# A change to a kernel

A Trainium2 kernel in raw Bass. Each change is traced through the code before it is run; then its result is given, and at the end why.

## The inputs

From the reference program:

~~~python
D_MODEL = 1024
BATCH = 1
SEQ = 512
DEPTH = 2
CHUNK = 64
MEM_LEN = 256
EPS = 1e-6
NEG_INF = -1e30
A_Q_HEADS = 8
A_KV_HEADS = 2
A_HEAD_DIM = 64
A_WINDOW = 128
A_WIN_CHUNKS = A_WINDOW // CHUNK
A_WIDTH = A_Q_HEADS * A_HEAD_DIM
B_HEADS = 4
B_KEY_DIM = 128
B_VAL_DIM = 128
B_WIDTH = B_HEADS * B_VAL_DIM
ROT_BASE = 10000.0
C_WIDTH = D_MODEL
C_CONV = 3
X_HEADS = 4
X_HEAD_DIM = D_MODEL // X_HEADS
EVEN_SPLITS = (A_WIDTH,
               A_KV_HEADS * A_HEAD_DIM,
               A_KV_HEADS * A_HEAD_DIM,
               A_WIDTH,
               B_HEADS * B_KEY_DIM,
               B_HEADS * B_KEY_DIM,
               B_WIDTH,
               B_WIDTH)
EVEN_IN = sum(EVEN_SPLITS)
EVEN_SPLIT_POINTS = tuple(int(p) for p in np.cumsum(EVEN_SPLITS)[:-1])
MIX_WIDTH = A_WIDTH + B_WIDTH
ODD_IN = 4 * C_WIDTH
N_EVEN = (DEPTH + 1) // 2
N_ODD = DEPTH // 2
DEPTH_2 = 1
POOL_WINDOWS = (2, 4, 8, 16)
POOL_GROUPS = 4
POOL_GROUP_DIM = D_MODEL // 8
MLA_HEADS = 8
def setup_inputs(seed=0):
    out = dict(first_inputs(seed))
    for name, value in second_inputs(seed + 1).items():
        if name != "x":
            out[name + "_2"] = value
    return out
def setup_inputs(seed=0):
    import zlib
    import numpy as np
    out = dict(_drawn_inputs(seed))
    spreads = {}
    factors = {'e_norm': 3.01,
     'e_sink': 64.0,
     'o_norm': 2.917,
     'o_conv_b': 3.846,
     'c_norm': 8.0,
     'c_mem_norm': 8.0,
     'gate_b_2': 6.28,
     'q_norm_g_2': 5.214,
     'kv_norm_g_2': 5.827,
     'mem_norm_g_2': 8.0,
     'b_router_group_2': 64.0,
     'b_router_expert_2': 31.384,
     'pool_scale_2': 8.0,
     'ffn_norm_g_2': 4.813}
    for name, (base, spread) in spreads.items():
        noise = np.random.default_rng([zlib.crc32(name.encode()), seed]).standard_normal(out[name].shape)
        drawn = base * np.exp(spread * noise) if base else spread * noise
        out[name] = __import__('jax').numpy.asarray(drawn.astype(out[name].dtype))
    for name, factor in factors.items():
        out[name] = (out[name] * factor).astype(out[name].dtype)
    return out
~~~

## The kernel

This version passes the check below. Parts that the changes do not touch are left out, as marked.

~~~python
from contextlib import ExitStack
import numpy as np
import concourse.bass as bass
from concourse import mybir
F32 = mybir.dt.float32
F32R = mybir.dt.float32r
I32 = mybir.dt.int32
ALU = mybir.AluOpType
ACT = mybir.ActivationFunctionType
AX = mybir.AxisListType
P = 128
T = 512
TT = T // P
D = 1024
KT = D // P
MEM = 256
MT = MEM // P
EPS = 1e-6
NEG = -1e30
BLOCKS = 8
RING = 3
# ... lines 22 to 27 stand in the diff
                  ("conv_w0", 8), ("conv_w1", 8), ("conv_w2", 8), ("conv_b", 8), ("final1", 8), ("mix", 8),
                  ("gate_b0", 8), ("gate_b1", 8), ("gate_b2", 8), ("q_norm", 3), ("kv_norm", 2),
                  ("pool_scale", 4), ("m2_norm", 8), ("ffn", 8), ("final2", 8), ("sink", 8), ("inv2", 1), ("sign2", 1)):
    VECTORS[_name] = (_at, _n)
    _at += _n
N_VECTORS = _at
STREAM = [
    ("e_aq", 4, 4, "each"), ("e_ak", 1, 1, "each"), ("e_bq", 4, 4, "each"), ("e_bk", 4, 4, "each"),
    ("e_av", 1, 1, "each"), ("e_bv", 4, 4, "last"),
    ("e_ag", 4, 4, "each"), ("e_bg", 4, 4, "each"), ("e_out", 8, 8, "each"),
    ("k0", 8, 8, "each"), ("v0a", 4, 2, "last"), ("v0b", 4, 2, "last"), ("q0", 8, 8, "each"),
    ("o0", 8, 8, "each"),
    ("conv", 32, 32, "each"), ("o_out", 8, 8, "each"),
    ("k1", 8, 8, "each"), ("v1a", 4, 2, "last"), ("v1b", 4, 2, "last"), ("q1", 8, 8, "each"),
    ("o1", 8, 8, "each"),
    ("qd", 3, 3, "each"), ("kvd", 2, 2, "each"), ("kr", 2, 2, "each"),
    ("uv0", 1, 4, "each"), ("uk0", 1, 4, "each"), ("uq0", 3, 8, "last"),
    ("uv1", 1, 4, "each"), ("uk1", 1, 4, "each"), ("uq1", 3, 8, "last"),
    ("br_mla", 16, 16, "each"),
    ("pool", 4, 4, "each"), ("pool_w", 1, 4, "each"), ("g_pool", 12, 16, "each"),
    ("k2", 4, 4, "each"), ("v2", 4, 2, "last"), ("xq", 4, 4, "each"), ("g_mem", 12, 16, "each"),
# ... lines 49 to 61 left out
        else:
            _used += 1
            RELEASE.append(("used", _used))
    _u += _n
    _a += _accs
# ... lines 67 to 73 stand in the diff
            return ctx.enter_context(nc.sbuf_tensor(name, shape, dt))
        def sem(name):
            return ctx.enter_context(nc.semaphore(name))
        w_ring = sb("w_ring", [P, RING, D])
        hi_ring = sb("hi_ring", [P, RING, D], F32R)
        lo_ring = sb("lo_ring", [P, RING, D], F32R)
        X = sb("X", [P, KT, T])
        xa_hi = sb("xa_hi", [P, KT, T], F32R)
        xa_lo = sb("xa_lo", [P, KT, T], F32R)
        yb_hi = sb("yb_hi", [P, KT, T], F32R)
# ... lines 84 to 86 left out
        U = sb("U", [P, KT, T])
        arena = sb("arena", [P, 11264])
        sumsq = sb("sumsq", [P, T])
        RB = sb("RB", [P, T])
        RBm = sb("RBm", [P, MEM])
        sq = sb("sq", [P, 2, T])
        ident = sb("ident", [P, P])
        ones = sb("ones", [P, P])
# ... lines 95 to 108 left out
        G = ps("G", [P, BANKS, T])
        S = ps("S", [P, 2, T])
        TR = ps("TR", [P, T])
        O = ps("O", [P, T])
        def V(name, j):
            return vec[:, VECTORS[name][0] + j:VECTORS[name][0] + j + 1]
        def A(lo, *shape):
            n = int(np.prod(shape))
            v = arena[:, lo:lo + n]
            if len(shape) == 2:
                v = v.rearrange("p (a b) -> p a b", a=shape[0])
            return v
# ... lines 121 to 126 left out
        low = sem("unit_low")
# ... lines 128 to 151 left out
        dve_order = sem("dve_order")
# ... lines 153 to 166 left out
        rope_f = sem("rope_arg")
        rope_s = sem("rope_sine")
        rt_land = sem("router_landed")
        h2_ready = sem("h2_ready")
        rt_full = sem("router_full")
# ... lines 172 to 188 stand in the diff
                 ("c1", KT, T, 1), ("f1", KT, T, 0), ("mix", KT, T, 1), ("qd", 3, T, 1), ("kvd", 2, T, 1),
                 ("m2", KT, MEM, 1), ("ffn", KT, T, 0), ("f2", KT, T, 0)]
        NB = {}
        tiles = splits = 0
        for i, (name, n, w, split) in enumerate(NORMS):
            NB[name] = (i, tiles, splits, n, w, split)
# ... lines 195 to 228 left out
        xk, xv = A(0, KT, MEM), A(2048, 2, D)
        xP, xPT = A(4096, 2, T), [A(5120, 4, T), A(7168, 4, T)]
        c_gb, c_gc, c_u, c_z, c_cv = A(0, T), A(512, T), A(1024, T), A(1536, T + 2), A(2560, T)
        c_gl, c_gs, c_y32 = A(3072, 2, T), A(4096, 2, T), A(5120, 2, T)
        RBq, RBk = A(0, T), A(512, T)
        krope = A(1024, 2, T)
        cos2, sin2 = A(2048, T), A(2560, T)
        cosq, sinq = A(3072, T), A(3584, T)
        maskc = A(4096, P)
        qrope = A(4992, 2, T)
        vh = A(6016, 4, T)
        mP, mPT = A(8064, 2, T), A(9088, 4, T)
        qn, kn = U[:, 0:4, :], U[:, 4:8, :]
        b_gl, b_gs, b_tmp = A(8064, 2, T), A(9088, 2, T), A(10112, T)
        pu, pa, pb_ = A(0, T + 16), A(528, T + 16), A(1056, T + 16)
        edge = A(1600, 4, 16)
        p_y32 = A(1664, 2, T)
        m2raw, q2 = A(0, KT, MEM), A(0, 4, T)
        k2t, v2t = A(2048, 4, MEM), A(3072, 2, T)
        P2, PT2 = A(4096, 2, T), [A(5120, 4, T), A(5120, 4, T)]
        rw = A(0, KT, 36)
        r_b, r_iota = A(288, 36), A(324, 32)
# ... lines 251 to 264 stand in the diff
            sp.dma_start(vec[:, :], vectors).then_inc(boot, 16)
            sp.dma_start(ident[:, :], ident_in).then_inc(boot, 16)
            sp.dma_start(X[:, :, :], x_in).then_inc(x_land, 16)
            sp.dma_start(cosT, tables[0]).then_inc(boot, 16)
            sp.dma_start(sinT, tables[1]).then_inc(boot, 16)
            sp.dma_start(RBm[:, :], window).then_inc(boot, 16)
            for n in range(RING):
                sp.dma_start(w_ring[:, n, :], stream[n]).then_inc(landed[n], 16)
            with sp.Fori(1, UNITS_PADDED // RING) as r:
                for s in range(RING):
                    sp.wait_ge(low, r * RING + (s + 1 - RING))
                    sp.dma_start(w_ring[:, s, :],
                                 stream[bass.ds(r * RING + s, 1)].rearrange("a p n -> (a p) n")
# ... lines 278 to 308 stand in the diff
            sp.wait_ge(stored, 16 * KT)
        @block.gpsimd
        def _(pool):
            nc.gpsimd.memset(ones[:, :], 1.0).then_inc(consts, 1)
            nc.gpsimd.memset(eps[:, :], EPS).then_inc(consts, 1)
            def lows(first, last):
                with pool.Fori(first // RING, last // RING) as r:
                    for s in range(RING):
                        pool.wait_ge(high, r * RING + (s + 1))
                        nc.gpsimd.tensor_tensor(lo_ring[:, s, :], w_ring[:, s, :], hi_ring[:, s, :],
                                                ALU.subtract).then_inc(low, 1)
            lows(0, UNITS_PADDED)
        @block.scalar
        def _(act):
            act.wait_ge(consts, 2)
            act.wait_ge(boot, 80)
            state = {"high": 0}
            def highs_through(n):
                while state["high"] <= min(n, UNITS_PADDED - 1):
                    m = state["high"]
                    act.wait_ge(landed[m % RING], 16 * (m // RING + 1))
                    if m >= RING:
                        kind, value = RELEASE[m - RING]
                        act.wait_ge(full if kind == "full" else used, value)
                    nc.scalar.activation(hi_ring[:, m % RING, :], w_ring[:, m % RING, :], ACT.Copy).then_inc(high, 1)
# ... lines 334 to 336 left out
            def norm_tile(name, f, src, gain, dst, ready):
                i, base, sbase, n, w, split = NB[name]
                act.wait_ge(*ready)
                if base + f >= 2:
                    act.wait_ge(ssq, base + f - 1)
                if f == 0 and i > 0:
                    act.wait_ge(bc_full, i)
                nc.scalar.activation(sq[:, (base + f) % 2, 0:w], src, ACT.Square).then_inc(xsq, 1)
                if split:
                    nc.scalar.activation(dst, src, ACT.Identity, scale=gain).then_inc(xhi, 1)
            def norm_root(name, width):
                i, _, _, n, w, _ = NB[name]
                act.wait_ge(col_full, i + 1)
                nc.scalar.activation(root[:, 0:w // P], O[:, 0:w // P], ACT.Sqrt, bias=eps[:, :],
                                     scale=1.0 / width).then_inc(col_root, 1)
# ... lines 352 to 363 left out
            def copy_t(u, dst, width, shape=None):
# ... lines 365 to 368 left out
                nc.scalar.activation(dst, src, ACT.Copy).then_inc(pt_ready, 1)
            def high_of(ready, src, dst):
                act.wait_ge(*ready)
                nc.scalar.activation(dst, src, ACT.Copy).then_inc(y_high, 1)
# ... lines 373 to 400 left out
            for h in range(4):
# ... lines 402 to 404 left out
                nc.scalar.activation(sq[:, 0, :], O[:, :], ACT.Square).then_inc(rsq, 1)
# ... lines 406 to 408 left out
                nc.scalar.activation(ret_root, TR[:, :], ACT.Sqrt, bias=eps[:, :], scale=1.0 / P).then_inc(rroot, 1)
                high_of((y_ready, YB["ret"] + h + 1), e_y32[:, h % 2, :], yb_hi[:, 4 + h, :])
            def mem_norm(name, raw, landed_sem, gain):
                for f in range(KT):
                    norm_tile(name, f, raw[:, f, :], V(gain, f), mem_hi[:, f, :], (landed_sem, 16))
# ... lines 414 to 455 left out
            act.dma_start(cosq.bitcast(I32), positions).then_inc(pos_land, 16)
# ... lines 457 to 521 left out
            for u in range(8):
                if u + 1 < 8:
                    one2(u + 1)
                hp, t = divmod(u, TT)
                copy_t(base + u, PT2[0][:, :, t * P:(t + 1) * P], T, True)
                if t == TT - 1:
                    for e in range(2):
                        j = 2 * hp + e
                        high_of((o_full, OB["x2"] + j + 1), O[:, :], yb_hi[:, j, :])
            branch("g_mem", GB["mem"], "gate_b2")
            act.dma_start(rw, router_w).then_inc(rt_land, 16)
            act.dma_start(r_b, router_b).then_inc(rt_land, 16)
            act.dma_start(r_iota, iota_in).then_inc(rt_land, 16)
# ... lines 535 to 540 stand in the diff
                act.wait_ge(rt_d, i + 1)
                if i == 0:
# ... lines 543 to 555 stand in the diff
            dve.wait_ge(consts, 2)
            dve.wait_ge(boot, 80)
            state = {"n": 0}
            def note(ins):
                ins.then_inc(dve_order, 1)
                state["n"] += 1
            def settle():
                dve.wait_ge(dve_order, state["n"])
            def do(ins):
                note(ins)
                settle()
            def norm_tile(name, f, src, gain, hi, lo):
                i, base, sbase, n, w, split = NB[name]
                if split:
                    dve.wait_ge(xhi, sbase + f + 1)
                    nc.vector.scalar_tensor_tensor(lo, src, gain, hi, ALU.mult, ALU.subtract).then_inc(xlo, 1)
                dve.wait_ge(xsq, base + f + 1)
                if f == 0:
                    if i:
                        dve.wait_ge(col_full, i)
                    nc.vector.tensor_copy(sumsq[:, 0:w], sq[:, (base + f) % 2, 0:w]).then_inc(ssq, 1)
                else:
                    dve.wait_ge(ssq, base + f)
                    nc.vector.tensor_tensor(sumsq[:, 0:w], sumsq[:, 0:w], sq[:, (base + f) % 2, 0:w],
                                            ALU.add).then_inc(ssq, 1)
            def norm_cols(name, dst):
                i, _, _, n, w, _ = NB[name]
# ... lines 583 to 590 left out
            def norm_bc(name, dst):
                i, _, _, n, w, _ = NB[name]
                dve.wait_ge(bc_full, i + 1)
                nc.vector.tensor_copy(dst[:, 0:w], TR[:, 0:w]).then_inc(rb_ready, 1)
# ... lines 595 to 600 left out
            def scaled(a, dst, by, w=T):
                take(a)
                nc.vector.tensor_tensor(dst, G[:, a % BANKS, 0:w], by, ALU.mult).then_inc(evac, 1)
            def by_token(a, dst, col):
                take(a)
                nc.vector.tensor_scalar(dst, G[:, a % BANKS, 0:T], col, None, ALU.mult).then_inc(evac, 1)
            def rotate_pair(a, heads, cos, sin):
# ... lines 608 to 614 left out
                for e in range(2):
                    r = slice(64 * e, 64 * e + 64)
                    note(nc.vector.tensor_tensor(heads[0:64, e, :], rot4[r, 0, :], rot4[r, 1, :], ALU.subtract))
                    ins = nc.vector.tensor_tensor(heads[64:P, e, :], rot4[r, 2, :], rot4[r, 3, :], ALU.add)
# ... lines 619 to 628 left out
            def maxima(u, heads, width, scale, mask=None, mask_at=0, sink=None):
                dve.wait_ge(s_full, u + 1)
                s = S[:, u % 2, 0:heads * width].rearrange("p (h w) -> p h w", h=heads)
                if mask is not None:
                    for h in range(heads):
                        part = S[:, u % 2, h * width + mask_at:(h + 1) * width]
# ... lines 635 to 640 left out
                else:
# ... lines 642 to 644 left out
                    nc.vector.tensor_tensor(snk[:, u % 2, 0:heads], sink, mx[:, u % 2, 0:heads],
                                            ALU.subtract).then_inc(s_max, 1)
                    settle()
            def normalise(u, heads, width, probs, sink=False):
# ... lines 649 to 653 left out
                for h in range(heads):
                    part = probs[:, u % 2, h * width:(h + 1) * width]
# ... lines 656 to 660 left out
            def low_of(src, hi, lo, signal):
                yl["high"] += 1
                dve.wait_ge(y_high, yl["high"])
                nc.vector.tensor_tensor(lo, src, hi, ALU.subtract).then_inc(signal, 1)
# ... lines 665 to 677 left out
            nc.vector.tensor_tensor(ak[64:P, 1, :], G[64:P, a % BANKS, :], RB[64:P, :], ALU.mult).then_inc(evac, 1)
# ... lines 679 to 735 left out
            def residual(stage, norm, gain):
                for f in range(KT):
                    a = ACC0[stage] + f
                    take(a)
                    nc.vector.tensor_tensor(X[:, f, :], X[:, f, :], G[:, a % BANKS, :], ALU.add).then_inc(evac, 1)
# ... lines 741 to 811 left out
            for dst, quarter in ((cos2, 0.25), (sin2, 0.0)):
# ... lines 813 to 819 left out
                nc.vector.tensor_scalar(dst, dst, -float(np.float32(np.pi)), None, ALU.max).then_inc(rope_f, 1)
# ... lines 821 to 842 left out
            for half in range(2):
# ... lines 844 to 851 left out
                for e in range(2):
                    a = ACC0[f"uq{half}"] + 4 + 2 * e
                    take(a + 1)
                    nc.vector.tensor_tensor(sq[:, 0, :], G[:, a % BANKS, :], cosq, ALU.mult).then_inc(evac, 1)
                    do(nc.vector.tensor_tensor(sq[:, 1, :], G[:, (a + 1) % BANKS, :], sinq, ALU.mult))
                    dve.wait_ge(evac, a + 1)
                    nc.vector.tensor_tensor(qrope[:, e, :], sq[:, 0, :], sq[:, 1, :], ALU.add).then_inc(evac, 1)
# ... lines 859 to 882 left out
            for g in range(4):
# ... lines 884 to 896 left out
                nc.vector.tensor_tensor(y[:, 0:16], y[:, 0:16], pu[:, 16:32], ALU.subtract).then_inc(y_ready, 1)
# ... lines 898 to 904 left out
            def branch(stage, g0, last=False):
                for f in range(0, KT, 2):
# ... lines 907 to 909 left out
                    for e in range(2):
# ... lines 911 to 915 left out
                        ins = nc.vector.tensor_tensor(U[:, f + e, :], U[:, f + e, :], b_tmp, ALU.add)
# ... lines 917 to 928 left out
            for j in range(4):
                scaled(ACC0["xq"] + j, q2[:, j, :], RB[:, :])
# ... lines 931 to 934 left out
            for u in range(8):
# ... lines 936 to 938 left out
                if u % TT == TT - 1:
                    for e in range(2):
                        j = u // TT * 2 + e
                        low_of(O[:, :], yb_hi[:, j, :], yb_lo[:, j, :], o_free)
            branch("g_mem", GB["mem"], last=True)
            for f in range(KT):
                low_of(U[:, f, :], xa_hi[:, f, :], xa_lo[:, f, :], y_low)
            residual("w_out", "ffn", None)
            norm_end("ffn", rc, RB)
# ... lines 948 to 953 stand in the diff
                note(nc.vector.tensor_tensor(r_lg[:, t, :], S[:, 0, t * 36:(t + 1) * 36], r_b, ALU.add))
            settle()
            lg, le = r_lg[:, :, 0:GROUPS], r_lg[:, :, GROUPS:36]
            def spread(v, n):
                return v.unsqueeze(2).broadcast_to([P, TT, n])
            def first_of(logits, top, n, scratch, index, onehot):
                do(nc.vector.tensor_reduce(top, logits, AX.X, ALU.max))
                do(nc.vector.tensor_tensor(scratch, logits, spread(top, n), ALU.is_equal))
                do(nc.vector.tensor_scalar(scratch, scratch, -64.0, 64.0, ALU.mult, ALU.add))
                iota = r_iota[:, 0:n].unsqueeze(1).broadcast_to([P, TT, n])
                do(nc.vector.tensor_tensor(scratch, scratch, iota, ALU.add))
                do(nc.vector.tensor_reduce(index, scratch, AX.X, ALU.min))
                do(nc.vector.tensor_tensor(onehot, iota, spread(index, n), ALU.is_equal))
            goh = r_t[1][:, :, 0:GROUPS]
            first_of(lg, r_s[0], GROUPS, r_t[2][:, :, 0:GROUPS], r_s[1], goh)
            nc.vector.tensor_tensor(r_t[0][:, :, 0:GROUPS], lg, spread(r_s[0], GROUPS), ALU.subtract).then_inc(rt_d, 1)
            dve.wait_ge(rt_e, 1)
            do(nc.vector.tensor_reduce(r_s[2], r_t[0][:, :, 0:GROUPS], AX.X, ALU.add))
            do(nc.vector.reciprocal(r_s[3], r_s[2]))
            do(nc.vector.tensor_scalar(goh, goh, -NEG, NEG, ALU.mult, ALU.add))
            for t in range(TT):
                note(nc.vector.tensor_tensor(r_t[3][:, t, :].rearrange("p (g e) -> p g e", g=GROUPS),
                                             le[:, t, :].rearrange("p (g e) -> p g e", g=GROUPS),
                                             goh[:, t, :].unsqueeze(2).broadcast_to([P, GROUPS, EPG]), ALU.add))
            settle()
            first_of(r_t[3], r_s[4], EXPERTS, r_t[2], r_s[5], r_t[4])
# ... lines 980 to 985 stand in the diff
            do(nc.vector.tensor_tensor(r_s[12], r_s[11], r_s[3], ALU.mult))
# ... lines 987 to 1008 stand in the diff
            for f in range(KT):
                nc.vector.scalar_tensor_tensor(U[:, f, :], X[:, f, :], V("final2", f), RB[:, :], ALU.mult,
                                               ALU.mult).then_inc(fin, 1)
        @block.tensor
        def _(pe):
            pe.wait_ge(consts, 2)
            pe.wait_ge(boot, 80)
            def mm(*args, **kw):
                return nc.tensor.matmul(*args, **kw)
            def three(out_ap, n, cols, hi, lo, first, last, weights_move=False):
                wh, wl = hi_ring[:, n % RING, cols], lo_ring[:, n % RING, cols]
                for i, (w, x) in enumerate(((wh, hi), (wh, lo), (wl, hi))):
                    a, b = (x, w) if weights_move else (w, x)
                    ins = mm(out_ap, a, b, start=first and i == 0, stop=last and i == 2)
                return ins
            def bank_free(a):
                if a >= BANKS:
                    pe.wait_ge(evac, a - BANKS + 1)
            def unit_ready(n):
                pe.wait_ge(low, n + 1)
            def tile(name, i, hi, lo, w=T, acc=None, k0=0, k=KT, part=0, ready=None):
# ... lines 1030 to 1033 left out
                for kk in range(k):
                    if ready:
                        pe.wait_ge(*ready(kk))
# ... lines 1037 to 1040 left out
            def wide(name, units, tiles, hi, lo, k0=0, k=KT):
# ... lines 1042 to 1045 left out
                for i in range(units):
                    n = UNIT0[name] + i
                    unit_ready(n)
                    for t in range(tiles):
                        for q in range(per):
                            kk = i * per + q
# ... lines 1052 to 1058 left out
            def norm_cols(name):
                i, base, _, n, w, _ = NB[name]
# ... lines 1061 to 1064 left out
            def norm_bc(name):
                i, _, _, _, w, _ = NB[name]
                pe.wait_ge(diag, i + 1)
                mm(TR[:, 0:w], ones[:, :], sq[:, 0, 0:w], start=True, stop=True).then_inc(bc_full, 1)
# ... lines 1069 to 1140 left out
            for h in range(4):
# ... lines 1142 to 1161 left out
                mm(TR[:, :], ones[:, :], sq[:, 0, :], start=True, stop=True).then_inc(rsum, 1)
            norm("m0")
            def project(stage, hi, lo, base=None, sems=None):
                for f in range(KT):
                    tile(stage, f, hi, lo, ready=(lambda kk: (sems, base + kk + 1)) if f == 0 else None)
            project("e_out", yb_hi, yb_lo, YL["swa"], y_low)
            def cross(i, norm_name):
# ... lines 1169 to 1179 left out
                pe.wait_ge(rb_ready, NB[norm_name][0] + 1)
# ... lines 1181 to 1234 left out
            pe.wait_ge(rb_ready, NB["kvd"][0] + 1)
            for half in range(2):
# ... lines 1237 to 1253 left out
                pe.wait_ge(evac, ACC0[f"uq{half}"] + 8)
                def scores(u):
# ... lines 1256 to 1261 left out
                    mm(s, qrope[:, hh // 2, q], krope[:, hh % 2, 0:w], start=False, stop=True).then_inc(s_full, 1)
# ... lines 1263 to 1300 left out
            pe.wait_ge(rb_ready, NB["m2"][0] + 1)
# ... lines 1302 to 1311 left out
            for u in range(8):
# ... lines 1313 to 1315 left out
                hp, t = divmod(u, TT)
                if t == TT - 1:
                    pe.wait_ge(pt_ready, base + u + 1)
                    for h in range(2):
# ... lines 1320 to 1322 left out
                        for m in range(MT):
                            ins = mm(O[:, :], v2t[:, m, j * P:(j + 1) * P], PT2[0][:, 2 * h + m, :],
                                     start=m == 0, stop=m == MT - 1)
                        ins.then_inc(o_full, 1)
            branch("g_mem", 0, lambda kk: (o_free, 24 + kk + 1))
            project("w_out", xa_hi, xa_lo, YL["merged"], y_low)
            norm("ffn")
            pe.wait_ge(rt_land, 48)
            for t in range(TT):
                for kk in range(KT):
                    pe.wait_ge(h2_ready, kk + 1)
# ... lines 1334 to 1365 stand in the diff
    return w.reshape(k, P, w.shape[1]).transpose(1, 0, 2).reshape(P, k * w.shape[1])
def units(w, n=P):
    return [blocks(w[:, c:c + n])[:, i:i + D] for c in range(0, w.shape[1], n)
            for i in range(0, w.shape[0] // P * n, D)]
def lay_out_stream(i):
# ... lines 1371 to 1374 left out
    def paired(w):
        return w.reshape(D, 2, 4, 64).transpose(0, 2, 1, 3).reshape(D, 512)
    def halves(w):
        return w.reshape(D, 2, 2, 2, 64).transpose(0, 1, 3, 2, 4).reshape(D, 512)
# ... lines 1379 to 1383 left out
    ya = w_out[0:512].reshape(2, 4, 64, D).transpose(1, 0, 2, 3).reshape(512, D)
# ... lines 1385 to 1398 left out
    for half in range(2):
# ... lines 1400 to 1445 left out
    return np.concatenate(parts, axis=1)
def shape_tables():
# ... lines 1448 to 1459 left out
    causal = np.where(np.arange(P)[None, :] <= np.arange(P)[:, None], 0.0, NEG)
    w = 2 ** (np.arange(4)[:, None] + 1)
    edge = np.broadcast_to(1.0 / np.minimum(np.arange(16)[None, :] + 1, w), (P, 4, 16))
    f = np.float32
    return rotary, decay.astype(f), window.astype(f), causal.astype(f), np.ascontiguousarray(edge, dtype=f)
def kernel(**inputs):
# ... lines 1466 to 1472 left out
    router_b = np.concatenate([i["b_router_group_2"][0], i["b_router_expert_2"][0]])
    gu = np.concatenate([i["w_gate_e_2"][0], i["w_up_e_2"][0]], axis=2)
    arrays = {
        "stream": lay_out_stream(i),
        "x_in": feature_major(i["x"][0]), "mem_in": feature_major(i["mem"][0]),
        "mem2_in": feature_major(i["mem_2"][0]), "vectors": lay_out_vectors(i),
        "rotary": rotary, "decay": decay, "window": window, "causal": causal, "edge": edge,
        "positions": np.broadcast_to(i["positions_2"].astype(np.int32), (P, T)),
# ... lines 1481 to 1486 stand in the diff
    arrays = {k: np.ascontiguousarray(v) for k, v in arrays.items()}
# ... lines 1488 to 1498 stand in the diff
~~~

## The check

Each version is built for the chip and then run in the instruction-level simulator with its race detector on. The run must end, and the outputs must be finite and agree with the reference within bounds. A version can fail by a data race, a semaphore race, a deadlock, NaN or inf, wrong values, a read of memory that it has not written, or a refusal by the build. The simulator fills memory that was never written with NaN and refuses most reads of bytes that still belong to an earlier tile.

## Change 1, to the kernel above

~~~diff
--- before.py
+++ after.py
@@ -22,6 +22,9 @@
 BANKS = 4
 EXPERTS, GROUPS, FFN = 32, 4, 256
 EPG = EXPERTS // GROUPS
+SLOTS = 64
+PAIRS = EXPERTS // 2
+ROUNDS = T // SLOTS
 VECTORS = {}
 _at = 0
 for _name, _n in (("e_norm", 8), ("c_norm0", 8), ("c_norm1", 8), ("m_norm0", 8), ("m_norm1", 8), ("o_norm", 8),
@@ -67,7 +70,7 @@
 UNITS = _u
 UNITS_PADDED = -(-UNITS // RING) * RING
 def build(nc, stream, x_in, mem_in, mem2_in, vectors, tables, decay, window, causal, pool_edge, positions, ident_in,
-          router_w, router_b, iota_in, w_gu, w_dn, weights_dram, out):
+          router_w, router_b, iota_in, slot_in, before_in, w_gu, w_dn, out):
     ctx = ExitStack()
     with ctx:
         def sb(name, shape, dt=F32):
@@ -172,17 +175,34 @@
         rt_d = sem("router_arg")
         rt_e = sem("router_exp")
         rt_w = sem("router_weights")
-        wt_full = sem("weights_t_full")
-        wt_sb = sem("weights_t")
-        wt_out = sem("weights_stored")
+        tm_full = sem("by_token_full")
+        tm_hi = sem("by_token_high")
+        tm_lo = sem("by_token_low")
+        rk_land = sem("rank_tables_landed")
+        m_ready = sem("assigned_ready")
+        rk_full = sem("rank_full")
+        flag = sem("overflow_known")
         ex_gu = [sem(f"expert_gu{i}") for i in range(2)]
-        ex_d = sem("expert_down")
-        ex_w = [sem(f"expert_w{i}") for i in range(2)]
-        eh_full = sem("expert_h_full")
+        ex_dn = [sem(f"expert_down{i}") for i in range(2)]
+        sel_done = sem("select_ready")
+        ws_full = sem("slot_weight_full")
+        ws_ready = sem("slot_weight_ready")
+        ws_half = sem("slot_weight_half")
+        slots_up = sem("slots_moved")
+        ga_full = sem("gathered")
+        xg_a = sem("gathered_copied_a")
+        xg_d = sem("gathered_copied_d")
+        st_full = sem("select_t_full")
+        st_ready = sem("select_t_ready")
+        gu_full = sem("gate_up_full")
         eh_silu = sem("expert_silu")
-        eh_act = sem("expert_act")
-        ey_full = sem("expert_y_full")
-        ey_add = sem("expert_y_added")
+        a_ready = sem("hidden_ready")
+        dn_full = sem("down_full")
+        ys_h = sem("result_high")
+        ys_l = sem("result_low")
+        sc_full = sem("scattered")
+        x_add = sem("moe_added")
+        moe_end = sem("moe_end")
         fin = sem("final_tiles")
         stored = sem("out_stored")
         NORMS = [("e", KT, T, 1), ("m0", KT, MEM, 1), ("c0", KT, T, 1), ("o", KT, T, 1), ("m1", KT, MEM, 1),
@@ -251,14 +271,23 @@
         r_lg = A(356, 4, 36)
         r_t = [A(512 + 128 * i, 4, 32) for i in range(8)]
         r_s = [A(1536 + 4 * i, 4) for i in range(16)]
-        wct = A(1664, T)
         gu_w = [A(4096, KT, 512), A(0, KT, 512)]
-        dn_w = A(8192, 2, D)
-        ex_a = A(10240, 2, T)
-        def xsilu(j):
-            return RB[:, :] if j == 0 else sumsq[:, :]
-        def ybank(f):
-            return (S[:, 0, :], S[:, 1, :], TR[:, :], O[:, :])[f % 4]
+        dn_w = [A(8192, 2, D), w_ring[:, 0:2, :]]
+        rank, wc = A(10240, 4, EXPERTS), A(10368, 4, EXPERTS)
+        slot_id = A(10496, P)
+        before = A(10624, P)
+        wslot = A(10752, 2)
+        count_max, overflow = A(10756, 1), A(10757, 1).bitcast(I32)
+        counts = A(10760, EXPERTS)
+        tok_hi = xa_hi[:, :, :].rearrange("p (t a) c -> p t (a c)", t=TT)
+        tok_lo = xa_lo[:, :, :].rearrange("p (t a) c -> p t (a c)", t=TT)
+        sel = [yb_hi[:, i, :].rearrange("p (t s) -> p t s", t=TT) for i in range(2)]
+        sel_t = [yb_hi[:, 2 + i, :] for i in range(2)]
+        ys_hi = yb_hi[:, 4:6, :]
+        ys_lo = yb_hi[:, 6:8, :]
+        xg = U[:, 0:2, :].rearrange("p a (b c) -> p (a b) c", c=P)
+        hid = U[:, 2, :].rearrange("p (j e s) -> p j e s", j=2, e=2)
+        silu_g = RB[:, 0:2 * P]
         block = ctx.enter_context(nc.Block())
         @block.sync
         def _(sp):
@@ -278,31 +307,26 @@
                                  ).then_inc(landed[s], 16)
             sp.wait_ge(evac, ACC0["g_mem"] + 16)
             sp.dma_start(gu_w[0], w_gu[0]).then_inc(ex_gu[0], 16)
-            sp.dma_start(dn_w, w_dn[0]).then_inc(ex_d, 16)
-            sp.wait_ge(wt_sb, 1)
-            sp.dma_start(weights_dram, wct[0:EXPERTS, :]).then_inc(wt_out, 16)
-            sp.wait_ge(wt_out, 16)
+            sp.dma_start(dn_w[0], w_dn[0]).then_inc(ex_dn[0], 16)
+            sp.wait_ge(low, UNITS_PADDED)
+            sp.dma_start(dn_w[1], w_dn[1]).then_inc(ex_dn[1], 16)
+            sp.wait_ge(flag, 1)
             sp.dma_start(gu_w[1], w_gu[1]).then_inc(ex_gu[1], 16)
-            for s in range(2):
-                sp.dma_start(sq[:, s, :], weights_dram[s:s + 1, :].broadcast_to([P, T])).then_inc(ex_w[s], 16)
-            def next_gu(r, s):
-                sp.wait_ge(eh_full, r * 4 + (2 * s - 2))
-                sp.dma_start(gu_w[s], w_gu[bass.ds(r * 2 + s, 1)].rearrange("a p k n -> (a p) k n")
-                             ).then_inc(ex_gu[s], 16)
-                sp.wait_ge(eh_act, r * 4 + (2 * s - 2))
-                sp.dma_start(sq[:, s, :], weights_dram[bass.ds(r * 2 + s, 1), :].broadcast_to([P, T])
-                             ).then_inc(ex_w[s], 16)
-            def next_dn(r, s):
-                sp.wait_ge(ey_full, r * 16 + 8 * s)
-                sp.dma_start(dn_w, w_dn[bass.ds(r * 2 + s, 1)].rearrange("a p k n -> (a p) k n")
-                             ).then_inc(ex_d, 16)
-            sp.wait_ge(ey_full, KT)
-            sp.dma_start(dn_w, w_dn[1]).then_inc(ex_d, 16)
-            with sp.Fori(1, EXPERTS // 2) as r:
-                next_gu(r, 0)
-                next_dn(r, 0)
-                next_gu(r, 1)
-                next_dn(r, 1)
+            def pair_loads(it, r):
+                for e in range(2):
+                    sp.wait_ge(gu_full, it * 2 + (e - 1))
+                    sp.dma_start(gu_w[e], w_gu[bass.ds(r * 2 + e, 1)].rearrange("a p k n -> (a p) k n")
+                                 ).then_inc(ex_gu[e], 16)
+                sp.wait_ge(dn_full, it * 2)
+                for e in range(2):
+                    sp.dma_start(dn_w[e], w_dn[bass.ds(r * 2 + e, 1)].rearrange("a p k n -> (a p) k n")
+                                 ).then_inc(ex_dn[e], 16)
+            with sp.Fori(1, PAIRS) as r:
+                pair_loads(r, r)
+            with sp.If(sp.value_load(overflow[0:1, 0:1]) > 0):
+                with sp.Fori(1, ROUNDS) as rd:
+                    with sp.Fori(0, PAIRS) as r:
+                        pair_loads(rd * PAIRS + r, r)
             for f in range(KT):
                 sp.wait_ge(fin, f + 1)
                 sp.dma_start(out[:, f, :], U[:, f, :]).then_inc(stored, 16)
@@ -535,6 +559,8 @@
             act.wait_ge(full, ACC0["g_mem"] + 16)
             for f in range(KT):
                 high_of((y_ready, YB["merged"] + f + 1), U[:, f, :], xa_hi[:, f, :])
+            act.dma_start(slot_id, slot_in).then_inc(rk_land, 16)
+            act.dma_start(before, before_in).then_inc(rk_land, 16)
             residual("w_out", "ffn", None)
             norm_root("ffn", D)
             for i, (dst, src) in enumerate(((r_s[1], None), (r_s[9], r_s[8]))):
@@ -543,13 +569,41 @@
                     nc.scalar.activation(r_t[0][:, :, 0:4], r_t[0][:, :, 0:4], ACT.Exp).then_inc(rt_e, 1)
                 else:
                     nc.scalar.activation(dst, src, ACT.Exp).then_inc(rt_e, 1)
-            with act.Fori(0, EXPERTS) as e:
-                for j in range(2):
-                    act.wait_ge(eh_full, e * 2 + (j + 1))
-                    nc.scalar.activation(xsilu(j), G[:, 2 * j, :], ACT.Silu).then_inc(eh_silu, 1)
+            for i in range(2 * TT):
+                act.wait_ge(tm_full, i + 1)
+                t, c = divmod(i, 2)
+                nc.scalar.activation(tok_hi[:, t, c * T:(c + 1) * T], G[:, i % BANKS, :], ACT.Copy).then_inc(tm_hi, 1)
+            def take_tokens(it, b):
+                act.wait_ge(ga_full, it * 2 + 1)
+                nc.scalar.activation(xg[:, 0:4, :], G[:, 0, :].rearrange("p (a b) -> p a b", b=P),
+                                     ACT.Copy).then_inc(xg_a, 1)
+                act.wait_ge(st_full, it + 1)
+                nc.scalar.activation(sel_t[b], TR[:, :], ACT.Copy).then_inc(st_ready, 1)
+            def pair(it, b, more=True):
+                act.wait_ge(gu_full, it * 2 + 2)
+                nc.scalar.activation(silu_g, O[:, 0:2 * P], ACT.Silu).then_inc(eh_silu, 1)
+                act.wait_ge(ws_ready, it + 1)
+                for c in range(2):
+                    act.wait_ge(dn_full, it * 2 + (c + 1))
+                    nc.scalar.activation(ys_hi[:, c, :], G[:, 2 + c, :], ACT.Copy,
+                                         scale=wslot[:, b:b + 1]).then_inc(ys_h, 1)
+                if more:
+                    take_tokens(it + 1, 1 - b)
+            def round_of(rd):
+                first = rd * PAIRS
+                take_tokens(first, 0)
+                pair(first, 0)
+                with act.Fori(0, PAIRS // 2 - 1) as r:
+                    for half in range(2):
+                        pair(r * 2 + (first + (1 + half)), 1 - half)
+                pair(first + (PAIRS - 1), 1, more=False)
+            round_of(0)
+            act.wait_ge(flag, 1)
+            with act.If(act.value_load(overflow[0:1, 0:1]) > 0):
+                with act.Fori(1, ROUNDS) as rd:
+                    round_of(rd)
             for f in range(KT):
-                i, base, _, _, w, _ = NB["f2"]
-                norm_tile("f2", f, X[:, f, :], None, None, (ey_add, EXPERTS * KT))
+                norm_tile("f2", f, X[:, f, :], None, None, (moe_end, 1))
             norm_root("f2", D)
         @block.vector
         def _(dve):
@@ -948,6 +1002,11 @@
             for f in range(KT):
                 nc.vector.scalar_tensor_tensor(U[:, f, :], X[:, f, :], V("ffn", f), RB[:, :], ALU.mult,
                                                ALU.mult).then_inc(h2_ready, 1)
+            for i in range(2 * TT):
+                dve.wait_ge(tm_hi, i + 1)
+                t, c = divmod(i, 2)
+                nc.vector.tensor_tensor(tok_lo[:, t, c * T:(c + 1) * T], G[:, i % BANKS, :],
+                                        tok_hi[:, t, c * T:(c + 1) * T], ALU.subtract).then_inc(tm_lo, 1)
             dve.wait_ge(rt_land, 48)
             dve.wait_ge(rt_full, 1)
             for t in range(TT):
@@ -980,6 +1039,14 @@
             do(nc.vector.scalar_tensor_tensor(r_t[3], r_t[4], 2 * NEG, r_t[3], ALU.mult, ALU.add))
             first_of(r_t[3], r_s[6], EXPERTS, r_t[2], r_s[7], r_t[5])
             nc.vector.tensor_tensor(r_s[8], r_s[6], r_s[4], ALU.subtract).then_inc(rt_d, 1)
+            nc.vector.tensor_tensor(r_t[6], r_t[4], r_t[5], ALU.add).then_inc(m_ready, 1)
+            dve.wait_ge(m_ready, 1)
+            dve.wait_ge(rk_full, 1)
+            do(nc.vector.scalar_tensor_tensor(rank, S[:, 1, 0:P].rearrange("p (t e) -> p t e", t=TT), 1.0, r_t[6],
+                                              ALU.add, ALU.mult))
+            note(nc.vector.tensor_scalar(rank, rank, -1.0, None, ALU.add))
+            do(nc.vector.tensor_reduce(count_max, S[:, 1, P:P + EXPERTS], AX.X, ALU.max))
+            do(nc.vector.tensor_scalar(overflow, count_max, SLOTS + 0.5, None, ALU.is_gt))
             dve.wait_ge(rt_e, 2)
             do(nc.vector.tensor_scalar(r_s[10], r_s[9], 1.0, None, ALU.add))
             do(nc.vector.reciprocal(r_s[11], r_s[10]))
@@ -987,22 +1054,67 @@
             do(nc.vector.tensor_tensor(r_s[13], r_s[12], r_s[9], ALU.mult))
             do(nc.vector.tensor_tensor(r_t[4], r_t[4], spread(r_s[12], EXPERTS), ALU.mult))
             do(nc.vector.tensor_tensor(r_t[5], r_t[5], spread(r_s[13], EXPERTS), ALU.mult))
-            nc.vector.tensor_tensor(r_t[4], r_t[4], r_t[5], ALU.add).then_inc(rt_w, 1)
-            dve.wait_ge(wt_full, 1)
-            nc.vector.tensor_copy(wct[0:EXPERTS, :], TR[0:EXPERTS, :]).then_inc(wt_sb, 1)
-            with dve.Fori(0, EXPERTS // 2) as r:
-                for s in range(2):
-                    dve.wait_ge(ex_w[s], r * 16 + 16)
-                    for j in range(2):
-                        dve.wait_ge(eh_silu, r * 4 + (2 * s + j + 1))
-                        nc.vector.tensor_tensor(xsilu(j), xsilu(j), G[:, 2 * j + 1, :], ALU.mult
-                                                ).then_inc(dve_order, 1)
-                        dve.wait_ge(dve_order, r * 4 + (state["n"] + 2 * s + j + 1))
-                        nc.vector.tensor_tensor(ex_a[:, j, :], xsilu(j), sq[:, s, :], ALU.mult).then_inc(eh_act, 1)
-                    for f in range(KT):
-                        dve.wait_ge(ey_full, r * 16 + (KT * s + f + 1))
-                        nc.vector.tensor_tensor(X[:, f, :], X[:, f, :], ybank(f), ALU.add).then_inc(ey_add, 1)
-            state["n"] += 2 * EXPERTS
+            nc.vector.tensor_tensor(wc, r_t[4], r_t[5], ALU.add).then_inc(flag, 1)
+            dve.wait_ge(flag, 1)
+            dve.wait_ge(rk_land, 32)
+            do(nc.vector.memset(hid, 0.0))
+            nc.vector.memset(counts[:, 0:1], 0.0).then_inc(x_add, KT)
+            dve.wait_ge(x_add, KT)
+            def select(it, r, b):
+                ids = slot_id.rearrange("p (e s) -> p e s", e=2).unsqueeze(1).broadcast_to([P, TT, 2, SLOTS])
+                places = rank[:, :, bass.ds(r * 2, 2)].unsqueeze(3).broadcast_to([P, TT, 2, SLOTS])
+                nc.vector.tensor_tensor(sel[b].rearrange("p t (e s) -> p t e s", e=2), places, ids,
+                                        ALU.is_equal).then_inc(sel_done, 1)
+            def take_tokens(it, b):
+                dve.wait_ge(ws_full, it + 1)
+                nc.vector.tensor_copy(wslot[0:SLOTS, b:b + 1], O[0:SLOTS, 0:1]).then_inc(ws_half, 1)
+                nc.vector.tensor_copy(wslot[SLOTS:P, b:b + 1], O[SLOTS:P, 1:2]).then_inc(ws_ready, 1)
+                dve.wait_ge(ga_full, it * 2 + 2)
+                nc.vector.tensor_copy(xg[:, 4:8, :], G[:, 1, :].rearrange("p (a b) -> p a b", b=P)).then_inc(xg_d, 1)
+            def pair(it, r, b, scatter=True, more=True, ahead=True):
+                dve.wait_ge(eh_silu, it + 1)
+                for e in range(2):
+                    s = slice(e * SLOTS, (e + 1) * SLOTS)
+                    g = silu_g.rearrange("p (j s) -> p j s", j=2)[:, :, s]
+                    u = O[:, 2 * P:4 * P].rearrange("p (j s) -> p j s", j=2)[:, :, s]
+                    nc.vector.tensor_tensor(hid[:, :, e, s], g, u, ALU.mult).then_inc(a_ready, 1)
+                if ahead:
+                    dve.wait_ge(st_full, it + 1)
+                    select(it + 2, r + 2 if not more else r + 2, b)
+                if scatter:
+                    add_scattered(it - 1)
+                for c in range(2):
+                    dve.wait_ge(ys_h, it * 2 + (c + 1))
+                    nc.vector.scalar_tensor_tensor(ys_lo[:, c, :], G[:, 2 + c, :], wslot[:, b:b + 1],
+                                                   ys_hi[:, c, :], ALU.mult, ALU.subtract).then_inc(ys_l, 1)
+                if more:
+                    take_tokens(it + 1, 1 - b)
+            def add_scattered(k):
+                for f in range(KT):
+                    dve.wait_ge(sc_full, k * KT + (f + 1))
+                    dve.wait_ge(x_add, k * KT + (f + 1))
+                    nc.vector.tensor_tensor(X[:, f, :], X[:, f, :], S[:, f % 2, :], ALU.add).then_inc(x_add, 1)
+            def round_of(rd):
+                first = rd * PAIRS
+                select(first, 0, 0)
+                select(first + 1, 1, 1)
+                take_tokens(first, 0)
+                pair(first, 0, 0, scatter=False)
+                with dve.Fori(0, PAIRS // 2 - 2) as r:
+                    for half in range(2):
+                        pair(r * 2 + (first + (1 + half)), r * 2 + (1 + half), 1 - half)
+                pair(first + (PAIRS - 3), PAIRS - 3, 1)
+                pair(first + (PAIRS - 2), PAIRS - 2, 0, ahead=False)
+                pair(first + (PAIRS - 1), PAIRS - 1, 1, more=False, ahead=False)
+                add_scattered(first + (PAIRS - 1))
+            round_of(0)
+            with dve.If(dve.value_load(overflow[0:1, 0:1]) > 0):
+                with dve.Fori(1, ROUNDS) as rd:
+                    dve.wait_ge(sel_done, rd * PAIRS)
+                    nc.vector.tensor_scalar(slot_id, slot_id, float(SLOTS), None, ALU.add).then_inc(slots_up, 1)
+                    dve.wait_ge(slots_up, rd)
+                    round_of(rd)
+            nc.vector.memset(counts[:, 1:2], 0.0).then_inc(moe_end, 1)
             for f in range(KT):
                 norm_tile("f2", f, X[:, f, :], None, None, None)
             norm_end("f2", rc, RB)
@@ -1334,32 +1446,88 @@
                     ins = mm(S[:, 0, t * 36:(t + 1) * 36], U[:, kk, t * P:(t + 1) * P], rw[:, kk, :],
                              start=kk == 0, stop=kk == KT - 1)
             ins.then_inc(rt_full, 1)
-            pe.wait_ge(rt_w, 1)
-            for t in range(TT):
-                ins = nc.tensor.transpose(TR[0:EXPERTS, t * P:(t + 1) * P], r_t[4][:, t, :], ident[:, :])
-            ins.then_inc(wt_full, 1)
-            pe.wait_ge(wt_sb, 1)
-            with pe.Fori(0, EXPERTS // 2) as r:
-                for s in range(2):
-                    pe.wait_ge(ex_gu[s], r * 16 + 16)
-                    for j in range(2):
-                        for part in range(2):
-                            for kk in range(KT):
-                                c = part * 256 + j * P
-                                ins = mm(G[:, 2 * j + part, :], gu_w[s][:, kk, c:c + P], U[:, kk, :],
-                                         start=kk == 0, stop=kk == KT - 1)
-                        ins.then_inc(eh_full, 1)
-                    pe.wait_ge(ex_d, r * 32 + (16 * s + 16))
-                    pe.wait_ge(eh_act, r * 4 + (2 * s + 2))
-                    for f in range(KT):
-                        if f >= 4 or s:
-                            pe.wait_ge(ey_add, r * 16 + (8 * s + f - 3))
-                        for kk in range(2):
-                            ins = mm(ybank(f), dn_w[:, kk, f * P:(f + 1) * P], ex_a[:, kk, :], start=kk == 0,
-                                     stop=kk == 1)
-                        ins.then_inc(ey_full, 1)
-                    if s:
-                        pe.wait_ge(ey_add, r * 16 + 16)
+            for i in range(2 * TT):
+                t, c = divmod(i, 2)
+                if i >= BANKS:
+                    pe.wait_ge(tm_lo, i - BANKS + 1)
+                for q in range(4):
+                    ins = nc.tensor.transpose(G[:, i % BANKS, q * P:(q + 1) * P], U[:, 4 * c + q, t * P:(t + 1) * P],
+                                              ident[:, :])
+                ins.then_inc(tm_full, 1)
+            pe.wait_ge(m_ready, 1)
+            pe.wait_ge(rk_land, 32)
+            for t in range(TT + 1):
+                last = t if t < TT else TT - 1
+                for q in range(last + 1):
+                    w = before if q == t else ones[:, :]
+                    ins = mm(S[:, 1, t * EXPERTS:(t + 1) * EXPERTS], w, r_t[6][:, q, :], start=q == 0, stop=q == last)
+            ins.then_inc(rk_full, 1)
+            pe.wait_ge(tm_lo, 2 * TT)
+            pe.wait_ge(flag, 1)
+            def take_tokens(it, r, b):
+                pe.wait_ge(sel_done, it + 1)
+                for t in range(TT):
+                    ins = mm(O[:, 0:2], sel[b][:, t, :].bitcast(F32), wc[:, t, bass.ds(r * 2, 2)], start=t == 0,
+                             stop=t == TT - 1)
+                ins.then_inc(ws_full, 1)
+                for f in range(KT):
+                    for t in range(TT):
+                        for i, part in enumerate((tok_hi, tok_lo)):
+                            ins = mm(G[:, f // 4, (f % 4) * P:(f % 4 + 1) * P], part[:, t, f * P:(f + 1) * P],
+                                     sel[b][:, t, :], start=t == 0 and i == 0, stop=t == TT - 1 and i == 1)
+                    if f % 4 == 3:
+                        ins.then_inc(ga_full, 1)
+                for t in range(TT):
+                    ins = nc.tensor.transpose(TR[:, t * P:(t + 1) * P], sel[b][:, t, :].bitcast(F32), ident[:, :])
+                ins.then_inc(st_full, 1)
+            def scatter(k, b):
+                pe.wait_ge(ys_l, k * 2 + 2)
+                pe.wait_ge(st_ready, k + 1)
+                for f in range(KT):
+                    pe.wait_ge(x_add, k * KT + (KT + f - 1))
+                    for i, part in enumerate((ys_hi, ys_lo)):
+                        ins = mm(S[:, f % 2, :], part[:, f // 4, (f % 4) * P:(f % 4 + 1) * P], sel_t[b],
+                                 start=i == 0, stop=i == 1)
+                    ins.then_inc(sc_full, 1)
+            def pair(it, r, b, before_it=True, more=True):
+                pe.wait_ge(xg_a, it + 1)
+                pe.wait_ge(xg_d, it + 1)
+                for e in range(2):
+                    pe.wait_ge(ex_gu[e], it * 16 + 16)
+                    s = slice(e * SLOTS, (e + 1) * SLOTS)
+                    for part in range(2):
+                        for j in range(2):
+                            c = part * FFN + j * P
+                            o = O[:, part * 2 * P + j * P + e * SLOTS:part * 2 * P + j * P + (e + 1) * SLOTS]
+                            for k in range(KT):
+                                ins = mm(o, gu_w[e][:, k, c:c + P], xg[:, k, s], start=k == 0, stop=k == KT - 1)
+                    ins.then_inc(gu_full, 1)
+                if before_it:
+                    scatter(it - 1, 1 - b)
+                pe.wait_ge(a_ready, it * 2 + 2)
+                for e in range(2):
+                    pe.wait_ge(ex_dn[e], it * 16 + 16)
+                for c in range(2):
+                    for e in range(2):
+                        for j in range(2):
+                            ins = mm(G[:, 2 + c, :], hid[:, j, e, :], dn_w[e][:, j, c * T:(c + 1) * T],
+                                     start=e == 0 and j == 0, stop=e == 1 and j == 1)
+                    ins.then_inc(dn_full, 1)
+                if more:
+                    take_tokens(it + 1, r + 1, 1 - b)
+            def round_of(rd):
+                first = rd * PAIRS
+                take_tokens(first, 0, 0)
+                pair(first, 0, 0, before_it=False)
+                with pe.Fori(0, PAIRS // 2 - 1) as r:
+                    for half in range(2):
+                        pair(r * 2 + (first + (1 + half)), r * 2 + (1 + half), 1 - half)
+                pair(first + (PAIRS - 1), PAIRS - 1, 1, more=False)
+                scatter(first + (PAIRS - 1), 1)
+            round_of(0)
+            with pe.If(pe.value_load(overflow[0:1, 0:1]) > 0):
+                with pe.Fori(1, ROUNDS) as rd:
+                    round_of(rd)
             norm("f2")
 def blocks(w):
     k = w.shape[0] // P
@@ -1481,6 +1649,8 @@
         "ident": np.eye(P, dtype=np.float32),
         "router_w": router.reshape(KT, P, 36).transpose(1, 0, 2), "router_b": np.broadcast_to(router_b, (P, 36)),
         "iota": np.broadcast_to(np.arange(EXPERTS, dtype=np.float32), (P, EXPERTS)),
+        "slots": np.broadcast_to(np.arange(P, dtype=np.float32) % SLOTS, (P, P)),
+        "before": np.triu(np.ones((P, P), np.float32), 1),
         "w_gu": gu.reshape(EXPERTS, KT, P, 2 * FFN).transpose(0, 2, 1, 3),
         "w_dn": i["w_down_e_2"][0].reshape(EXPERTS, 2, P, D).transpose(0, 2, 1, 3),
     }
@@ -1488,11 +1658,11 @@
     nc = _bacc.Bacc("TRN2", target_bir_lowering=False, num_devices=1)
     args = [nc.dram_tensor(f"in_{k}_dram", v.shape, mybir.dt.from_np(v.dtype), kind="ExternalInput").ap() for k, v in arrays.items()]
     names = dict(zip(arrays, args))
-    spread = nc.dram_tensor("routing_dram", (EXPERTS, T), F32, kind="Internal").ap()
     out = nc.dram_tensor("out_dram", (P, KT, T), F32, kind="ExternalOutput").ap()
     build(nc, names["stream"], names["x_in"], names["mem_in"], names["mem2_in"], names["vectors"], names["rotary"],
           names["decay"], names["window"], names["causal"], names["edge"], names["positions"], names["ident"],
-          names["router_w"], names["router_b"], names["iota"], names["w_gu"], names["w_dn"], spread, out)
+          names["router_w"], names["router_b"], names["iota"], names["slots"], names["before"],
+          names["w_gu"], names["w_dn"], out)
     r = _run(nc, [{f"in_{k}_dram": v for k, v in arrays.items()}], core_ids=[0])
     got = r.results[0]["out_dram"]
     return np.ascontiguousarray(got.transpose(2, 1, 0)).reshape(1, T, D)
~~~

### Trace

1. Hunks in order.
 - Constants: adds `SLOTS` 64, `PAIRS` 16, `ROUNDS` 8.
 - `build` signature: drops `weights_dram`, adds `slot_in`, `before_in`.
 - Semaphores: drops `wt_*`, `ex_d`, `ex_w`, `eh_full`, `eh_act`, `ey_*`; adds `tm_*`, `rk_*`, `m_ready`, `flag`, the gather/scatter set and `moe_end`.
 - Views: `dn_w[1]` on `w_ring`, tables at arena 10240 to 10792, `tok_hi`/`tok_lo` on `xa_hi`/`xa_lo`, `sel`, `sel_t`, `ys_*` on `yb_hi`, `xg` and `hid` on `U`, `silu_g` on `RB`.
 - SP: loads two experts per pair, with a conditional overflow tail.
 - ACT, hunk 535: two table DMAs before `residual("w_out", ...)`. Hunk 543: a `tm_hi` loop, then pair code in place of the expert loop.
 - DVE, hunk 948: a `tm_lo` loop after the `h2_ready` writes. Hunk 980: rank and overflow. Hunk 987: select, gather, scatter and rounds.
 - PE, hunk 1334: transposes to G, rank matmuls into S[:, 1], and pairs.
 - Host: adds `slots` and `before`, removes the internal DRAM tensor.

2. Arena tables. `slot_id` is A(10496, P), 10496 to 10623, and lies on the tail of `b_tmp`, A(10112, T), 10112 to 10623. Could the ACT DMA overwrite it while the merge still reads it? The DMA stands after all eight `high_of((y_ready, YB["merged"] + f + 1), U[:, f, :], ...)`. Those waits cover the final U tiles, whose printed add `U[:, f + e, :], U[:, f + e, :], b_tmp` is the last reader of `b_tmp` shown. The increment itself is on a left-out line, but U is being read as finished there. `before` at 10624 to 10751, `wslot` at 10752, `counts` to 10791: all below 11264.

3. `dn_w[1]` is `w_ring[:, 0:2, :]`, 2 × 1024 columns. Its first load sits behind `sp.wait_ge(low, UNITS_PADDED)`. Each `low` increment follows a Pool read of `w_ring` that itself waited on `high`, so both readers of the ring are done. All ring loads have been issued by then, so SP holds nothing back from those units.

4. `gu_w[1]` covers arena 0 to 4095, over `rw`, `r_lg`, `r_t` and `r_s`. The load waits `flag` ≥ 1, given by the DVE write of `wc`, the last reader of `r_t[4]` and `r_t[5]`. Before it DVE waits `rk_full` (PE finished with `r_t[6]`) and `rt_e` 2 (ACT finished with `r_s`). The tables `rank` and `wc` are outside that span.

5. Transpose stage, PE side. After `rt_full`, i runs 0 to 7. For i = 0 to 3 no evacuation wait is made; for i = 4 `pe.wait_ge(tm_lo, 1)`, for i = 7 `tm_lo` ≥ 4. Banks are i % 4. The w_out residual has emptied G before `U` exists, since `h2_ready` 8 was waited. PE therefore reaches `tm_full` = 4, then stops at `tm_lo` ≥ 1.

6. Who gives `tm_lo`? DVE, hunk 948:
 `dve.wait_ge(tm_hi, i + 1)` then the subtract `.then_inc(tm_lo, 1)`.
 At i = 0 it needs `tm_hi` ≥ 1. This loop stands directly after the `h2_ready` loop and directly before `dve.wait_ge(rt_land, 48)` and `dve.wait_ge(rt_full, 1)`.

7. Who gives `tm_hi`? Only ACT:
 `nc.scalar.activation(tok_hi[...], G[:, i % BANKS, :], ACT.Copy).then_inc(tm_hi, 1)`.
 In ACT's program that loop follows the loop `for i, (dst, src) in enumerate(((r_s[1], None), (r_s[9], r_s[8])))`, whose body opens with `act.wait_ge(rt_d, i + 1)`. The `for i in range(2 * TT)` line is at the outer indentation, so both `rt_d` waits, 1 and 2, come first.

8. Who gives `rt_d`? DVE in two places. The first is `nc.vector.tensor_tensor(r_t[0][:, :, 0:GROUPS], lg, spread(r_s[0], GROUPS), ALU.subtract).then_inc(rt_d, 1)`, after the logits and `first_of`. The second is `nc.vector.tensor_tensor(r_s[8], r_s[6], r_s[4], ALU.subtract).then_inc(rt_d, 1)`. Both stand after the `tm_hi` loop of step 6.

9. Run by hand. After `norm_root("ffn")` ACT stops at `rt_d` ≥ 1 with `rt_d` = 0. DVE finishes `h2_ready` = 8 and stops at `tm_hi` ≥ 1 with `tm_hi` = 0. PE does the logits (`rt_full` = 1), four transposes groups (`tm_full` = 4), and stops at `tm_lo` ≥ 1. SP stops at `flag`, if not earlier at `low`. Pool can at most finish its lows.

10. Could ACT run the copy past its own wait? The Trainium skill's architecture page gives each engine its own instruction stream and program counter, and its PSUM page calls the ScalarE and VectorE queues strict FIFO; only TensorE pulls weight loads ahead. So neither engine passes its blocked wait. No other printed increment of `rt_d` or `tm_hi` exists, and the removed blocks gave neither. The hunks show both junctions whole, so no left-out line lies between.

11. Could something stop it earlier? New operands before the stall: `tok_hi` view splits 8 into 4 × 2 with 2 × 512 = 1024 columns, shape [128, 4, 1024], and c = 0, 1 picks 512. The transposes are fp32 in and fp32 in PSUM, 4 × 128 columns in one bank. ACT and DVE read PSUM and write SBUF. Legal on each count.

12. Later code, legality only. `select` compares [P, 4, 2, 64] broadcasts; output `sel` is F32R in `yb_hi`, and readers that need F32 bitcast it. `O[:, 0:2]` outputs two columns on 128 slot partitions; DVE then reads partitions 0 to 63 and 64 to 127 separately. `overflow` is one I32 column, written before `flag`; SP, ACT and PE wait `flag` before `value_load`, and DVE waits `flag` itself. Whether the builder accepts each register-indexed form cannot be settled from the printed lines; none shows a plain violation.

13. Pair counters, first trips: `x_add` starts at 8; scatter k = 0, f = 0 needs 7, f = 1 needs 8, f = 2 needs 9, matching the two S banks. DVE's add at f = 0 waits `x_add` ≥ 1 with 8 already counted, while f = 0 needs only its own X tile. No earlier stop comes from here, since the code is not reached.

14. Weighing. The cycle ACT (`rt_d`) → DVE (`tm_hi`) → ACT is certain on every schedule and is met before any expert work. PE's stop is a consequence of it. The accesses preceding it are ordered by the lines in steps 2 to 5. A build refusal over a dynamic operand is a lesser possibility. The forecast is a deadlock right after the FFN norm.

Verdict before the run: it deadlocks (chance of passing: 2 in 100).

### Result

The version deadlocked.

~~~text
DeadlockException: Deadlock detected!
simulate(): machine quiescent with 57 timeline(s) still parked — deadlock:
  core 0 I-102: parked on SemWait { wait: SyncWait { sync_type: semaphore, id: 160, ant_name: Some("overflow_known"), wait_mode: sem_ge_imm, wait_value: Some(1), wait_reg: None }, receive_overhead_ns: 0 }
  core 0 I-12221: parked on SemWait { wait: SyncWait { sync_type: semaphore, id: 156, ant_name: Some("by_token_low"), wait_mode: sem_ge_imm, wait_value: Some(1), wait_reg: None }, receive_overhead_ns: 29 }
~~~

## Trying a fix

Step 9 found this stall. The printed `by_token_low` wait at 1 is PE at its fifth transpose group; the `overflow_known` wait at 1 is likely SP. Of 57 parked timelines two are shown. ACT must copy tokens before its first `rt_d` wait, matching DVE's order.

~~~diff
--- before.py
+++ after.py
@@ -564,4 +564,8 @@
             residual("w_out", "ffn", None)
             norm_root("ffn", D)
+            for i in range(2 * TT):
+                act.wait_ge(tm_full, i + 1)
+                t, c = divmod(i, 2)
+                nc.scalar.activation(tok_hi[:, t, c * T:(c + 1) * T], G[:, i % BANKS, :], ACT.Copy).then_inc(tm_hi, 1)
             for i, (dst, src) in enumerate(((r_s[1], None), (r_s[9], r_s[8]))):
                 act.wait_ge(rt_d, i + 1)
@@ -570,8 +574,4 @@
                 else:
                     nc.scalar.activation(dst, src, ACT.Exp).then_inc(rt_e, 1)
-            for i in range(2 * TT):
-                act.wait_ge(tm_full, i + 1)
-                t, c = divmod(i, 2)
-                nc.scalar.activation(tok_hi[:, t, c * T:(c + 1) * T], G[:, i % BANKS, :], ACT.Copy).then_inc(tm_hi, 1)
             def take_tokens(it, b):
                 act.wait_ge(ga_full, it * 2 + 1)
~~~

ACT's copies now need only `tm_full`, which PE gives after `h2_ready` and the logits; DVE's `tm_lo` then frees the banks, and both engines go on to the router. No count or space changes. The remaining risk is a fault in the pair code that never ran: its counters and reuse of `O`, `TR`, `hid` and `wslot` come out ordered by hand, but they rest on one engine's instructions finishing in order. A pass is likely. Chance of passing: 73 in 100.

The patched version passed the check.

The run confirms that the moved loop ends the stall and that the pair code after it ends with right values; the patched version was not run on a chip. The patch cures the fault, gives up no part of the change and adds no wait. "ACT must copy tokens before its first `rt_d` wait" is too strong: DVE's loop could instead stand between its second `rt_d` increment and `dve.wait_ge(rk_full, 1)`.

## Why change 1 failed

The rule: two engines that run in program order have to meet their mutual handshakes in an order that lets each wait be fed. It follows from the code's waits and the Trainium skill's PSUM page, where the ScalarE and VectorE queues are strict FIFO. Before the change there was no `tm_hi` handshake, so nothing on VectorE ahead of `rt_d` waited for an increment that ScalarE gave after it. A chip would hang too, on any schedule; not run.

The trace in hindsight. The verdict was right. Steps 6 to 9 decided it and hold, and step 9 foretold the TensorE stop that the message shows. Step 2 rested partly on a left-out increment, as it said. Step 12 left open whether the builder accepts the register-indexed operands; the program reached the simulator, so that closes. The pair counters of step 13 were not reached in the failing run; the patched version keeps them unchanged and passed with them. Whether the overflow branch was taken is not shown by the result.

To carry over. When a change adds a two-engine handshake beside an existing handshake between the same two engines, write out each engine's waits and increments in program order and check that both engines meet the two handshakes in an order that lets each wait be fed.
